# A change to a kernel

A Trainium2 kernel in Tile. Each change is traced through the code before it is run; then its result is given, and at the end why.

## The inputs

From the reference program:

~~~python
D_MODEL = 1024
BATCH = 1
SEQ = 256
DEPTH = 2
CHUNK = 64
Q_BLOCK = 128
N_MIXERS = 3
N_HEADS = 16
HEAD_DIM = D_MODEL // N_HEADS
INNER = N_HEADS * HEAD_DIM
IDX_HEADS = 8
IDX_DIM = 64
TOPK_MAX = 256
DIFF_HEADS = N_HEADS // 2
DIFF_DIM = HEAD_DIM
ROPE_THETA = 10000.0
LN_EPS = 1e-5
RMS_EPS = 1e-5
ALPHA = (2.0 * DEPTH) ** 0.25
BETA = (8.0 * DEPTH) ** -0.25
A_IN = 4 * INNER + IDX_HEADS * IDX_DIM + IDX_HEADS + IDX_DIM
B_IN = 4 * INNER
C_IN = 4 * INNER
N_MEM = 256
GRID_W = 64
EPS = 1e-6
FOURIER_GROUPS = 4
FOURIER_GROUP_DIM = D_MODEL // 8
FOURIER_WIDTH = FOURIER_GROUPS * FOURIER_GROUP_DIM
NA_HEADS = 4
NA_HEAD_DIM = D_MODEL // 8
NA_WIDTH = NA_HEADS * NA_HEAD_DIM
NA_KH = 8
NA_KW = 16
AB_IN_WIDTH = FOURIER_WIDTH + 3 * NA_WIDTH
AB_OUT_WIDTH = FOURIER_WIDTH + NA_WIDTH
CONV_WIDTH = 3
XA_HEADS = 4
XA_HEAD_DIM = D_MODEL // XA_HEADS
D_FF = 2 * D_MODEL
N_EVEN = (DEPTH + 1) // 2
N_ODD = DEPTH // 2
_drawn_inputs = setup_inputs
def setup_inputs(seed=0):
    out = dict(first_inputs(seed))
    for name, value in second_inputs(seed + 1).items():
        if name != "x":
            out[name + "_2"] = value
    return out
def setup_inputs(seed=0):
    import zlib
    import numpy as np
    out = dict(_drawn_inputs(seed))
    spreads = {}
    factors = {'rpb_2': 8.0, 'xa_norm_g_2': 3.354, 'ffn_conv_b_2': 3.534}
    for name, (base, spread) in spreads.items():
        noise = np.random.default_rng([zlib.crc32(name.encode()), seed]).standard_normal(out[name].shape)
        drawn = base * np.exp(spread * noise) if base else spread * noise
        out[name] = __import__('jax').numpy.asarray(drawn.astype(out[name].dtype))
    for name, factor in factors.items():
        out[name] = (out[name] * factor).astype(out[name].dtype)
    return out
~~~

## The kernel

This version passes the check below.

~~~python
from contextlib import ExitStack
import numpy as np
import concourse.bass as bass
import concourse.tile as tile
from concourse import mybir
from concourse._compat import with_exitstack
F32 = mybir.dt.float32
F32R = mybir.dt.float32r
AF = mybir.ActivationFunctionType
OP = mybir.AluOpType
AX = mybir.AxisListType
S = 256
D = 1024
KT = D // 128
HEADS = 16
ALPHA = 4.0 ** 0.25
NEG = -1e30
OUT_OF_REACH = -3.0e38
TAKEN = -3.3e38
COLS = {}
_n = 0
for _name, _w in (("mem", 8), ("mix0", 8), ("mix1", 8), ("xa0", 8), ("xa1", 8), ("ffn0", 8), ("ffn1", 8),
                  ("conv_c", 24), ("conv_w0", 48), ("conv_w1", 48), ("conv_b0", 16), ("conv_b1", 16)):
    COLS[_name] = (_n, _w)
    _n += _w
N_COLS = _n
@with_exitstack
def kernel_body(ctx: ExitStack, tc: tile.TileContext, I, out, dbg=None):
    nc = tc.nc
    V, A, T, G = nc.vector, nc.scalar, nc.tensor, nc.gpsimd
    const = ctx.enter_context(tc.tile_pool(name="const", bufs=1))
    hpool = ctx.enter_context(tc.tile_pool(name="hpool", bufs=1))
    big = ctx.enter_context(tc.tile_pool(name="big", bufs=11))
    wrp = ctx.enter_context(tc.tile_pool(name="wrp", bufs=3))
    whp = ctx.enter_context(tc.tile_pool(name="whp", bufs=6))
    wlp = ctx.enter_context(tc.tile_pool(name="wlp", bufs=6))
    sm = ctx.enter_context(tc.tile_pool(name="sm", bufs=3))
    tiny = ctx.enter_context(tc.tile_pool(name="tiny", bufs=6))
    psum = ctx.enter_context(tc.tile_pool(name="psum", bufs=1, space=bass.MemoryType.PSUM))
    ctx.enter_context(tc.manual_schedule(engines={mybir.EngineType.PE}))
    def b8(name, shape, dt=F32):
        return big.tile(shape, dt, tag="b8", name=name)
    def ps_proj(shape):
        return psum.tile(shape, F32, tag="pj", name="pj", bufs=4)
    def ps_logit(shape):
        return psum.tile(shape, F32, tag="lg", name="lg", bufs=2)
    def ps_trans(shape):
        return psum.tile(shape, F32, tag="tp", name="tp", bufs=1)
    def ps_out(shape):
        return psum.tile(shape, F32, tag="po", name="po", bufs=1)
    def s1(name, shape, dt=F32):
        return sm.tile(shape, dt, tag="s1", name=name, bufs=3)
    def s15(name, shape, dt=F32):
        return sm.tile(shape, dt, tag="s15", name=name, bufs=6)
    def s2(name, shape, dt=F32):
        return sm.tile(shape, dt, tag="s2", name=name, bufs=6)
    def s25(name, shape, dt=F32):
        return sm.tile(shape, dt, tag="s25", name=name, bufs=2)
    h = hpool.tile([128, 2, D], F32, name="h")
    xr = I["x"].rearrange("(t p) d -> p t d", p=128)
    def load_x(t):
        for c in range(2):
            nc.sync.dma_start(h[:, t, c * 512:c * 512 + 512], xr[:, t, c * 512:c * 512 + 512])
    load_x(0)
    ident = const.tile([128, 128], F32, name="ident")
    nc.scalar.dma_start(ident, I["ident"])
    rope = const.tile([128, 2, 2, 2, 32], F32, name="rope")
    nc.scalar.dma_start(rope, I["rope"].rearrange("(t p) a b c -> p t a b c", p=128))
    cols = const.tile([128, N_COLS], F32, name="cols")
    nc.scalar.dma_start(cols, I["cols"])
    bmask = const.tile([128, 128], F32, name="bmask")
    nc.scalar.dma_start(bmask, I["bmask"])
    half = const.tile([128, 1], F32, name="half")
    V.memset(half, -0.5)
    ones = const.tile([128, 256], F32, name="ones")
    V.memset(ones, 1.0)
    def col(name, i):
        o, w = COLS[name]
        return cols[:, o + i:o + i + 1]
    def wview(name):
        return I[name].rearrange("(k p) n -> p k n", p=128)
    loaded = {}
    hold = []
    def load(key, parts=1):
        if key is None or key in loaded:
            return
        name, k0, k, c0, c1 = key
        n = c1 - c0
        raw = wrp.tile([128, k, n], F32, tag="wr", name="wr")
        for a in range(0, k, k // parts):
            nc.sync.dma_start(raw[:, a:a + k // parts], wview(name)[:, k0 + a:k0 + a + k // parts, c0:c1])
        step = k // 2
        hs, ls = [], []
        with ExitStack() as behind:
            for ins in hold:
                behind.enter_context(tc.issue_after(ins.ins))
            for a in range(0, k, step):
                hi = whp.tile([128, step, n], F32R, tag="wh", name="wh")
                lo = wlp.tile([128, step, n], F32R, tag="wl", name="wl")
                A.activation(hi, raw[:, a:a + step], AF.Copy)
                V.tensor_tensor(lo, raw[:, a:a + step], hi.bitcast(F32), OP.subtract)
                hs.append(hi)
                ls.append(lo)
        every = slice(None)
        loaded[key] = ((lambda i, cs=every: hs[i // step][:, i % step, cs]),
                       (lambda i, cs=every: ls[i // step][:, i % step, cs]))
    def weight(key):
        load(key)
        return loaded.pop(key)
    def split(hi, lo, src):
        a = A.activation(hi, src, AF.Copy)
        return a, V.tensor_tensor(lo, src, hi.bitcast(F32), OP.subtract)
    class Unit:
        def __init__(self, cost, go, key=None, label=None):
            self.cost, self.go, self.key, self.label = cost, go, key, label
    def ahead(units, i, then):
        for u in units[i + 1:]:
            if u.key is not None:
                return load(u.key)
        load(then)
    def first_key(units):
        return next((u.key for u in units if u.key is not None), None)
    def run(units, then=None):
        for i, u in enumerate(units):
            load(u.key)
            ahead(units, i, then)
            u.go()
    def weave(main, *lanes, pace=0, window=2, then=None):
        now, seen = 0.0, {}
        pos = [[0] * len(jobs) for jobs in lanes]
        ready = [[0.0] * len(jobs) for jobs in lanes]
        last0 = [-1e9] * len(lanes)
        def due(n, j):
            jobs, at = lanes[n], pos[n]
            i = at[j]
            if i == len(jobs[j]) or (j and at[j - 1] <= i and at[j - 1] < len(jobs[j - 1])):
                return None
            if i == 0 and j >= window and at[j - window] < 2 and len(jobs[j - window]) > 1:
                return None
            f, c, d, lab = jobs[j][i]
            if lab is not None and lab not in seen:
                return None
            r = ready[n][j] + d
            if lab is not None:
                r = max(r, seen[lab] + 1500)
            if i == 0:
                r = max(r, last0[n] + pace)
            return r
        def step(force=False):
            nonlocal now
            best = None
            for n, jobs in enumerate(lanes):
                for j in range(len(jobs)):
                    r = due(n, j)
                    if r is not None and (force or r <= now):
                        key = (r,) if force else (-pos[n][j], r)
                        if best is None or key < best[0]:
                            best = (key, n, j, r)
            if best is None:
                return False
            _, n, j, r = best
            f, c, d, lab = lanes[n][j][pos[n][j]]
            f()
            now = max(now, r)
            if pos[n][j] == 0:
                last0[n] = now
            now += c
            pos[n][j] += 1
            ready[n][j] = now
            return True
        for i, u in enumerate(main):
            load(u.key)
            ahead(main, i, then)
            u.go()
            now += u.cost
            if u.label is not None:
                seen[u.label] = now
            step()
        while step(True):
            pass
    def label(units, name):
        units[-1].label = name
        return units
    def proj_t(name, n0, xT, evac):
        xh, xl = xT
        st = {}
        key = (name, 0, KT, n0, n0 + 256)
        def begin():
            st["w"] = weight(key)
            st["ps"] = ps_proj([128, 2, 256])
        def part(f, ks, lo):
            fs = slice(f * 128, f * 128 + 128)
            (wh, wl), ps = st["w"], st["ps"]
            for k in ks:
                if lo:
                    T.matmul(ps[:, f], wl(k, fs), xh[:, k], start=False, stop=(k == KT - 1))
                else:
                    T.matmul(ps[:, f], wh(k, fs), xh[:, k], start=(k == 0), stop=False)
                    T.matmul(ps[:, f], wh(k, fs), xl[:, k], start=False, stop=False)
        def unit(i):
            f, j = divmod(i, 3)
            def go():
                if i == 0:
                    begin()
                part(f, range(KT) if j == 2 else range(4 * j, 4 * j + 4), j == 2)
                if i == 5:
                    evac(st["ps"])
            return go
        return [Unit(870, unit(i), key if i == 0 else None) for i in range(6)]
    def proj_x(name, pieces, xT, evac, kc=4):
        xh, xl = xT
        c0, c1 = pieces[0][0], pieces[-1][1]
        st = {}
        def unit(k0, t, pi, j):
            a, b = pieces[pi]
            cs = slice(a - c0, b - c0)
            ts = slice(t * 128, t * 128 + 128)
            begin = t == 0 and pi == 0 and j == 0
            key = (name, k0, kc, c0, c1)
            def go():
                if begin:
                    if k0 == 0:
                        st["b"] = [[ps_proj([128, d - c]) for (c, d) in pieces] for _ in range(2)]
                    st["w"] = weight(key)
                wh, wl = st["w"]
                o = st["b"][t][pi]
                hk = kc // 2
                for k in range(kc) if j == 2 else range(j * hk, j * hk + hk):
                    if j < 2:
                        T.matmul(o, xh[:, k0 + k, ts], wh(k, cs), start=(k0 + k == 0), stop=False)
                        T.matmul(o, xl[:, k0 + k, ts], wh(k, cs), start=False, stop=False)
                    else:
                        T.matmul(o, xh[:, k0 + k, ts], wl(k, cs), start=False, stop=(k0 + k == KT - 1))
                if k0 + kc == KT and pi == len(pieces) - 1 and j == 2:
                    evac(t, st["b"][t])
            return Unit(kc * (b - a) * 0.422, go, key if begin else None)
        return [unit(k0, t, pi, j) for k0 in range(0, KT, kc) for t in range(2) for pi in range(len(pieces)) for j in range(3)]
    def proj_out(wname, xT, groups):
        xh, xl = xT
        st = {"b": {}, "w": {}}
        res = []
        for gi, k0 in enumerate(groups):
            first, end = gi == 0, gi == len(groups) - 1
            order = [(t, c) for t in range(2) for c in range(2)] if end else [(t, c) for c in range(2) for t in range(2)]
            def unit(t, c, j, k0=k0, first=first, end=end):
                ts = slice(t * 128, t * 128 + 128)
                key = (wname, k0, 4, c * 512, c * 512 + 512) if t == 0 and j == 0 else None
                def go():
                    if key:
                        st["w"][c] = weight(key)
                    if first and j == 0:
                        st["b"][t, c] = ps_proj([128, 512])
                    wh, wl = st["w"][c]
                    o = st["b"][t, c]
                    for k in range(4) if j == 2 else range(2 * j, 2 * j + 2):
                        if j == 2:
                            T.matmul(o, xh(k0 + k, ts), wl(k), start=False, stop=(end and k == 3))
                        else:
                            T.matmul(o, xh(k0 + k, ts), wh(k), start=(first and k == 0), stop=False)
                            T.matmul(o, xl(k0 + k, ts), wh(k), start=False, stop=False)
                return Unit(860, go, key)
            res.append([unit(t, c, j) for t, c in order for j in range(3)])
        return res, st["b"]
    def power(var):
        r = tiny.tile([128, 1], F32, name="rstd")
        G.tensor_tensor(r, var, half, OP.pow)
        return r
    def sumsq(src, ssq, c):
        junk = s2("junk", [128, 512])
        return A.activation(junk, src[:, c * 512:c * 512 + 512], AF.Square, scale=1.0 / 32.0, accum_out=ssq[:, c:c + 1])
    def rms_r(ssq):
        v = tiny.tile([128, 1], F32, name="ms")
        V.tensor_scalar(v, ssq[:, 0:1], ssq[:, 1:2], 1e-6, op0=OP.add, op1=OP.add)
        return power(v)
    def trans_half(xT, s, t, q, gname):
        xh, xl = xT
        ts = slice(t * 128, t * 128 + 128)
        ps = ps_logit([128, 4, 128])
        for i in range(4):
            k = 4 * q + i
            T.transpose(ps[:, i], s[:, k * 128:k * 128 + 128], ident)
        if gname is None:
            ks = slice(4 * q, 4 * q + 4)
            ends = split(xh[:, ks, ts], xl[:, ks, ts], ps)
        else:
            for i in range(4):
                k = 4 * q + i
                a = A.activation(xh[:, k, ts], ps[:, i], AF.Copy, scale=col(gname, k))
                v = V.scalar_tensor_tensor(xl[:, k, ts], ps[:, i], col(gname, k), xh[:, k, ts].bitcast(F32),
                                           op0=OP.mult, op1=OP.subtract)
            ends = (a, v)
        return ends
    def new_xT():
        return b8("xh", [128, KT, 256], F32R), b8("xl", [128, KT, 256], F32R)
    def add_rms(bank, t, gname=None):
        ssq = tiny.tile([128, 2], F32, name="ssq")
        for c in range(2):
            cs = slice(c * 512, c * 512 + 512)
            V.tensor_tensor(h[:, t, cs], bank[t, c], h[:, t, cs], OP.add)
            q = sumsq(h[:, t], ssq, c)
        return rms_r(ssq), q
    def scaled(dst, src, r):
        for c in range(2):
            cs = slice(c * 512, c * 512 + 512)
            i = V.tensor_scalar(dst[:, cs], src[:, cs], r, None, op0=OP.mult)
        return i
    def add_ln(bank, t, layer, gb):
        st = tiny.tile([128, 2, 6], F32, name="bnst")
        for c in range(2):
            cs = slice(c * 512, c * 512 + 512)
            V.scalar_tensor_tensor(h[:, t, cs], h[:, t, cs], ALPHA, bank[t, c], op0=OP.mult, op1=OP.add)
            V.bn_stats(st[:, c], h[:, t, cs])
        mv = tiny.tile([128, 2], F32, name="mv")
        V.bn_aggr(mv, st)
        ve = tiny.tile([128, 1], F32, name="ms")
        V.tensor_scalar(ve, mv[:, 1:2], 1e-5, None, op0=OP.add)
        r = power(ve)
        for c in range(2):
            cs = slice(c * 512, c * 512 + 512)
            V.scalar_tensor_tensor(h[:, t, cs], h[:, t, cs], mv[:, 0:1], gb[:, 0, cs], op0=OP.subtract, op1=OP.mult)
            i = V.scalar_tensor_tensor(h[:, t, cs], h[:, t, cs], r, gb[:, 1, cs], op0=OP.mult, op1=OP.add)
        return i
    def ln_params(layer):
        gb = b8("lngb", [128, 2, D])
        for i, nm in enumerate(("ln_g", "ln_b")):
            src = I[nm]
            nc.scalar.dma_start(gb[:, i], bass.AP(tensor=src.tensor, offset=src.offset + layer * D, ap=[[0, 128], [1, D]]))
        return gb
    def boundary(last, bank, gname, fill, then, ln=None):
        xT = new_xT()
        gb = ln_params(ln) if ln is not None else None
        xn = b8("xn", [128, 2, D]) if gname is not None else None
        src = {}
        nxt, then = then, first_key(fill) or then
        def norm(t):
            if ln is not None:
                i = add_ln(bank, t, ln, gb)
                if gname is None:
                    src[t] = h[:, t]
                    return [i]
                ssq = tiny.tile([128, 2], F32, name="ssq")
                for c in range(2):
                    q = sumsq(h[:, t], ssq, c)
                r = rms_r(ssq)
            else:
                r, q = add_rms(bank, t)
            src[t] = xn[:, t]
            return [scaled(xn[:, t], h[:, t], r), q]
        def transposes(t):
            for q in range(2):
                ends = trans_half(xT, src[t], t, q, gname)
            return ends
        run(last[:6], then)
        hold[:] = norm(0)
        if ln is None:
            run(last[6:10])
            transposes(0)
            run(last[10:])
            hold[:] = norm(1)
            cut = min(5, len(fill))
            run(fill[:cut], first_key(fill[cut:]) or nxt)
        else:
            run(last[6:])
            hold[:] = norm(1)
            first, cut = len(fill) // 3, (5 * len(fill)) // 6
            run(fill[:first], first_key(fill[first:]) or nxt)
            transposes(0)
            run(fill[first:cut], first_key(fill[cut:]) or nxt)
        ends = transposes(1)
        run(fill[cut:], nxt)
        hold[:] = ends
        return xT
    def dump(n):
        if dbg is not None and dbg == n:
            nc.sync.dma_start(out.rearrange("(t p) d -> p t d", p=128), h)
            return True
        return False
    KV = {}
    def memory():
        mem = b8("mem", [128, 2, D])
        nc.sync.dma_start(mem, I["mem"].rearrange("(t p) d -> p t d", p=128))
        xT = KV["m"] = (b8("mh", [128, KT, 256], F32R), b8("ml", [128, KT, 256], F32R))
        steps = []
        for t in range(2):
            ssq = tiny.tile([128, 2], F32, name="ssq")
            for c in range(2):
                sumsq(mem[:, t], ssq, c)
            s = mem[:, t]
            scaled(s, s, rms_r(ssq))
            for q in range(2):
                steps.append((lambda s=s, t=t, q=q: trans_half(xT, s, t, q, "mem"), 450, 14000 if not steps else 4000, None))
        return steps
    def kv_units(layer):
        w = f"xa_wkv{layer}"
        def lazily(us, part, nm, shape):
            f = us[0].go
            def first():
                KV[layer, part] = b8(nm, shape)
                f()
            us[0].go = first
            return us
        us = []
        for i in range(4):
            def evac(ps, i=i):
                A.activation(KV[layer, "k"][:, 2 * i:2 * i + 2], ps, AF.Copy)
            us.append(proj_t(w, i * 256, KV["m"], evac))
        lazily(us[0], "k", "kmT", [128, KT, 256])
        vs = []
        for i in range(4):
            def evac(t, bk, i=i):
                A.activation(KV[layer, "v"][:, t, i * 256:i * 256 + 256], bk[0], AF.Copy)
            vs.append(proj_x(w, [(D + i * 256, D + i * 256 + 256)], KV["m"], evac, kc=KT))
        lazily(vs[0], "v", "vm", [128, 2, D])
        return us + vs
    filler = []
    def fill(n):
        return sum((filler.pop(0) for _ in range(min(n, len(filler)))), [])
    def rotate(dst, ps, t, nh):
        v = ps.rearrange("p (h a d) -> p h a d", a=2, d=32)
        tmp = s2("ropet", [128, nh, 2, 32])
        c = rope[:, t, 0][:, None].to_broadcast([128, nh, 2, 32])
        s = rope[:, t, 1][:, None].to_broadcast([128, nh, 2, 32])
        d = dst.rearrange("p (h a d) -> p h a d", a=2, d=32)
        V.tensor_tensor(d, v, c, OP.mult)
        V.tensor_tensor(tmp, v[:, :, ::-1], s, OP.mult)
        V.tensor_tensor(d, d, tmp, OP.add)
    def heads_T(dstT, f0, src, t, nf):
        ps = ps_trans([128, nf, 128])
        for i in range(nf):
            T.transpose(ps[:, i], src[:, i * 128:i * 128 + 128], ident)
        A.activation(dstT[:, f0:f0 + nf, t * 128:t * 128 + 128], ps, AF.Copy)
    SEGS = ((0, 0, 128), (1, 128, 256))
    def head_steps(weights_of, qT, kT, v, sg, gate, oh, ol):
        st = {}
        def logits(hd):
            pb, f = (hd % 2) * 64, hd // 2
            ps = ps_logit([128, 384])
            T.matmul(ps[:, 0:128], qT[pb:pb + 64, f, 0:128], kT[pb:pb + 64, f, 0:128], start=True, stop=True)
            T.matmul(ps[:, 128:384], qT[pb:pb + 64, f, 128:256], kT[pb:pb + 64, f, 0:256], start=True, stop=True)
            st["P", hd] = weights_of(ps)
        def trans(hd):
            P = st.pop(("P", hd))
            pt_ps = ps_trans([128, 384])
            for i in range(3):
                T.transpose(pt_ps[:, i * 128:i * 128 + 128], P[:, i * 128:i * 128 + 128], ident)
            pt = st["pt", hd] = s15("pt", [128, 384])
            A.activation(pt, pt_ps, AF.Copy)
        def values(hd):
            pt = st.pop(("pt", hd))
            if hd % 2 == 0:
                st["po"] = ps_out([128, 256])
            po = st["po"]
            pb, f = (hd % 2) * 64, hd // 2
            hs = slice(hd * 64, hd * 64 + 64)
            T.matmul(po[pb:pb + 64, 0:256], v[:, 0, hs], pt[:, 0:256], start=True, stop=False)
            T.matmul(po[pb:pb + 64, 128:256], v[:, 1, hs], pt[:, 256:384], start=False, stop=True)
            if hd % 2 == 1:
                og = s1("og", [128, 256])
                if gate == 1.0:
                    V.tensor_tensor(og, po, sg[:, f], OP.mult)
                else:
                    V.scalar_tensor_tensor(og, po, gate, sg[:, f], op0=OP.mult, op1=OP.mult)
                split(oh[:, f], ol[:, f], og)
        return logits, trans, values
    def chains(steps, heads, after, after_v, costs, wait):
        logits, trans, values = steps
        return [[(lambda i=i: logits(i), costs[0], 0, after(i)), (lambda i=i: trans(i), costs[1], wait, None),
                 (lambda i=i: values(i), costs[2], 2500, after_v(i))] for i in range(heads)]
    def layer_a(xT):
        w = "w_in_a"
        qiT = b8("qiT", [128, 4, 256])
        kiT = s1("kiT", [128, 256])
        wi = const.tile([128, 2, 8], F32, name="wi")
        irots = {}
        def idx_evac(t, bk):
            raw = s25("iraw", [128, 584])
            A.activation(raw[:, :292], bk[0], AF.Copy)
            A.activation(raw[:, 292:], bk[1], AF.Copy)
            V.tensor_scalar(wi[:, t], raw[:, 512:520], 8.0 ** -0.5, None, op0=OP.mult)
            rot = irots[t] = s25("irot", [128, 640])
            rotate(rot[:, :512], raw[:, :512], t, 8)
            rotate(rot[:, 512:576], raw[:, 520:584], t, 1)
            V.tensor_copy(rot[:, 576:640], rot[:, 512:576])
        def idx_T(t):
            heads_T(qiT, 0, irots[t][:, :512], t, 4)
            heads_T(kiT[:, None], 0, irots[t][:, 512:640], t, 1)
        mask = const.tile([128, 384], F32, name="amask")
        acc = mask
        def score(hd):
            pb, f = (hd % 2) * 64, hd // 2
            ps = ps_logit([128, 384])
            for t, o, n in SEGS:
                T.matmul(ps[:, o:o + n], qiT[pb:pb + 64, f, t * 128:t * 128 + 128], kiT[pb:pb + 64, 0:n], start=True, stop=True)
            rel = s15("lgs", [128, 384])
            A.activation(rel, ps, AF.Relu, scale=0.125)
            for t, o, n in SEGS:
                if hd == 0:
                    V.tensor_scalar(acc[:, o:o + n], rel[:, o:o + n], wi[:, t, 0:1], None, op0=OP.mult)
                else:
                    V.scalar_tensor_tensor(acc[:, o:o + n], rel[:, o:o + n], wi[:, t, hd:hd + 1], acc[:, o:o + n],
                                           op0=OP.mult, op1=OP.add)
            if hd == 7:
                V.memset(acc[0:64, 64:128], OUT_OF_REACH)
                V.memset(acc[0:64, 128 + 192:128 + 256], OUT_OF_REACH)
                for r in range(8):
                    for t, o, n in SEGS:
                        m8 = tiny.tile([128, 8], F32, name="m8")
                        V.max(m8, acc[:, o:o + n])
                        V.match_replace(acc[:, o:o + n], m8, acc[:, o:o + n], TAKEN)
                V.tensor_scalar(mask, acc, TAKEN, NEG, op0=OP.is_gt, op1=OP.mult)
        qT = b8("qT", [128, KT, 256])
        kT = b8("kT", [128, KT, 256])
        v = b8("v", [128, 2, D])
        sg = b8("sg", [128, KT, 256])
        oh = b8("oh", [128, KT, 256], F32R)
        ol = b8("ol", [128, KT, 256], F32R)
        rots = {}
        def qk_half(nm, base, c):
            def evac(t, bk):
                rot = rots[nm, c, t] = s2("rot", [128, 512])
                rotate(rot, bk[0], t, 8)
            return proj_x(w, [(base + c * 512, base + c * 512 + 512)], xT, evac)
        def qk_T(nm, c, units):
            dst = qT if nm == "q" else kT
            tr = [Unit(440, lambda t=t: heads_T(dst, 4 * c, rots.pop((nm, c, t)), t, 4)) for t in range(2)]
            return units[:6] + [tr[0]] + units[6:8] + label([tr[1]], (nm, c)) + units[8:]
        def v_half(c):
            def evac(t, bk):
                A.activation(v[:, t, c * 512:c * 512 + 512], bk[0], AF.Copy)
            return proj_x(w, [(2048 + c * 512, 2048 + c * 512 + 512)], xT, evac)
        def g_piece(i):
            def evac(ps):
                e = s2("sige", [128, 2, 256])
                A.activation(e, ps, AF.Tanh, scale=0.5)
                V.scalar_tensor_tensor(sg[:, 2 * i:2 * i + 2], e, 1.0, ps, op0=OP.add, op1=OP.mult)
            return label(proj_t(w, 3072 + i * 256, xT, evac), ("g", i))
        def weights_of(ps):
            lg = s15("lgs", [128, 384])
            mx = tiny.tile([128, 2], F32, name="mx")
            for t, o, n in SEGS:
                V.tensor_tensor_reduce(out=lg[:, o:o + n], in0=ps[:, o:o + n], in1=mask[:, o:o + n], scale=1.0,
                                       scalar=-3e38, op0=OP.add, op1=OP.max, accum_out=mx[:, t:t + 1])
            nm = tiny.tile([128, 2], F32, name="nm")
            V.tensor_scalar(nm, mx, -0.125, None, op0=OP.mult)
            P = s15("P", [128, 384])
            sums = tiny.tile([128, 2], F32, name="sums")
            for t, o, n in SEGS:
                A.activation(P[:, o:o + n], lg[:, o:o + n], AF.Exp, bias=nm[:, t:t + 1], scale=0.125,
                             accum_out=sums[:, t:t + 1])
            rec = tiny.tile([128, 2], F32, name="rec")
            V.reciprocal(rec, sums)
            for t, o, n in SEGS:
                V.tensor_scalar(P[:, o:o + n], P[:, o:o + n], rec[:, t:t + 1], None, op0=OP.mult)
            return P
        early = g_piece(0) + g_piece(1) + v_half(0) + qk_half("k", 1024, 0) + qk_T("k", 0, qk_half("q", 0, 0))
        idx = proj_x(w, [(4096, 4388), (4388, 4680)], xT, idx_evac, kc=2)
        for t in range(2):
            for q in range(2):
                trans_half(xT, h[:, t], t, q, None)
            run(idx[6 * t:6 * t + 6], first_key(idx[12:]))
        run(idx[12:], first_key(early))
        jobs = [[(lambda t=t: idx_T(t), 550, 5500 + 1000 * t, None)] for t in range(2)] + [[(lambda i=i: score(i), 650, 1500 if i == 0 else 0, None)] for i in range(8)]
        weave(early, jobs, then=(w, 0, 4, 1536, 2048))
        groups, bank = proj_out("w_out_a", (lambda k, ts: oh[:, k, ts], lambda k, ts: ol[:, k, ts]), (0, 4))
        jobs = chains(head_steps(weights_of, qT, kT, v, sg, 0.5, oh, ol), HEADS,
                      lambda i: ("q", i // 8), lambda i: ("g", i // 4) if i >= 8 else None, (650, 330, 350), 6500)
        main = (qk_T("q", 0, qk_half("k", 1024, 1)) + qk_T("k", 1, qk_half("q", 0, 1)) + qk_T("q", 1, v_half(1))
                + g_piece(2) + g_piece(3))
        mem = memory()
        filler.extend(kv_units(0))
        main += fill(2) + groups[0]
        weave(main, jobs, [mem], pace=3700, window=3, then=first_key(groups[1]))
        return groups[1], bank
    def layer_b(xT):
        w = "w_in_b"
        qT = b8("qT", [128, KT, 256])
        kT = b8("kT", [128, KT, 256])
        v = b8("v", [128, 2, D])
        sg = b8("sg", [128, KT, 256])
        oh = b8("oh", [128, KT, 256], F32R)
        ol = b8("ol", [128, KT, 256], F32R)
        def qk_piece(nm, i):
            dst, base = (qT, 0) if nm == "q" else (kT, 1024)
            def evac(ps):
                A.activation(dst[:, 2 * i:2 * i + 2], ps, AF.Copy)
            return label(proj_t(w, base + i * 256, xT, evac), (nm, i))
        def v_half(c):
            def evac(t, bk):
                A.activation(v[:, t, c * 512:c * 512 + 512], bk[0], AF.Copy)
            return proj_x(w, [(2048 + c * 512, 2048 + c * 512 + 512)], xT, evac)
        def g_piece(i):
            def evac(ps):
                e = s2("sige", [128, 2, 256])
                A.activation(e, ps, AF.Sigmoid)
                V.tensor_tensor(sg[:, 2 * i:2 * i + 2], ps, e, OP.mult)
            return label(proj_t(w, 3072 + i * 256, xT, evac), ("g", i))
        def weights_of(ps):
            for o in (0, 256):
                V.tensor_tensor(ps[:, o:o + 128], ps[:, o:o + 128], bmask, OP.add)
            beta = s15("P", [128, 384])
            u = s15("lgs", [128, 384])
            A.activation(u, ps, AF.Sigmoid, scale=-0.125)
            A.activation(beta, ps, AF.Sigmoid, scale=0.125)
            for t, o, n in SEGS:
                r = u[:, o:o + n][:, ::-1]
                V.tensor_tensor_scan(r, r, ones[:, :n], 1.0, OP.mult, OP.mult)
            for t, o, n in SEGS:
                V.tensor_tensor(beta[:, o:o + n - 1], beta[:, o:o + n - 1], u[:, o + 1:o + n], OP.mult)
            return beta
        groups, bank = proj_out("w_out_b", (lambda k, ts: oh[:, k, ts], lambda k, ts: ol[:, k, ts]), (0, 4))
        jobs = chains(head_steps(weights_of, qT, kT, v, sg, 1.0, oh, ol), HEADS,
                      lambda i: ("q", i // 4), lambda i: ("g", i // 4), (650, 330, 350), 6500)
        main = qk_piece("k", 0) + qk_piece("q", 0) + v_half(0)
        main += qk_piece("k", 1) + qk_piece("q", 1) + g_piece(0) + g_piece(1)
        main += qk_piece("k", 2) + qk_piece("q", 2) + qk_piece("k", 3) + qk_piece("q", 3)
        main += v_half(1) + g_piece(2) + g_piece(3) + groups[0]
        weave(main, jobs, pace=3700, window=3, then=first_key(groups[1]))
        return groups[1], bank
    def softmax(ps, scale, bias=None):
        mx = tiny.tile([128, 2], F32, name="mx")
        if bias is not None:
            lg = s2("lg2", [128, 2, 256])
            V.scalar_tensor_tensor(lg, ps, scale, bias, op0=OP.mult, op1=OP.add)
            scale = 1.0
        else:
            lg = ps
        V.tensor_reduce(mx, lg, AX.X, OP.max)
        nm = tiny.tile([128, 2], F32, name="nm")
        V.tensor_scalar(nm, mx, -scale, None, op0=OP.mult)
        P = s2("P2", [128, 2, 256])
        sums = tiny.tile([128, 2], F32, name="sums")
        for t in range(2):
            A.activation(P[:, t], lg[:, t], AF.Exp, bias=nm[:, t:t + 1], scale=scale, accum_out=sums[:, t:t + 1])
        rec = tiny.tile([128, 2], F32, name="rec")
        V.reciprocal(rec, sums)
        for t in range(2):
            V.tensor_scalar(P[:, t], P[:, t], rec[:, t:t + 1], None, op0=OP.mult)
        return P
    def trans_P(P):
        pt_ps = ps_trans([128, 2, 256])
        for t in range(2):
            for k in range(2):
                T.transpose(pt_ps[:, k, t * 128:t * 128 + 128], P[:, t, k * 128:k * 128 + 128], ident)
        pt = s2("pt2", [128, 2, 256])
        A.activation(pt, pt_ps, AF.Copy)
        return pt
    def mix0(xT):
        w = "w_in_ab"
        dft_s = b8("dft_s", [128, 2, 2, 256])
        nc.scalar.dma_start(dft_s, I["dft_s"].rearrange("a (t p) s -> p a t s", p=128))
        dft_d = s1("dft_d", [128, 2, 128])
        nc.scalar.dma_start(dft_d, I["dft_d"].rearrange("a p d -> p a d"))
        oh = b8("oh", [128, KT, 256], F32R)
        ol = b8("ol", [128, KT, 256], F32R)
        qk = b8("naqk", [128, 8, 256])
        zv = b8("zv", [128, 8, 256])
        zf = zv[:, 0:4]
        v = zv[:, 4:8].rearrange("p (t a) b -> p t (a b)", t=2)
        st = {}
        biases = {}
        def load_bias(hd):
            biases[hd] = s2("nab", [128, 2, 256])
            nc.sync.dma_start(biases[hd], I["na_bias"][hd].rearrange("(t p) k -> p t k", p=128))
        load_bias(0)
        load_bias(1)
        def qk_piece(i):
            def evac(ps):
                A.activation(qk[:, 2 * i:2 * i + 2], ps, AF.Copy)
            return label(proj_t(w, 512 + i * 256, xT, evac), ("qk", i))
        def z_piece(i):
            def evac(ps):
                A.activation(zf[:, 2 * i:2 * i + 2], ps, AF.Copy)
            return label(proj_t(w, i * 256, xT, evac), ("z", i))
        def v_all():
            def evac(t, bk):
                A.activation(v[:, t], bk[0], AF.Copy)
            return label(proj_x(w, [(1536, 2048)], xT, evac), "v")
        def logits(hd):
            ps = ps_logit([128, 2, 256])
            for t in range(2):
                T.matmul(ps[:, t], qk[:, hd, t * 128:t * 128 + 128], qk[:, 4 + hd], start=True, stop=True)
            st["P", hd] = softmax(ps, 128.0 ** -0.5, biases.pop(hd))
            if hd < 2:
                load_bias(hd + 2)
        def trans(hd):
            st["pt", hd] = trans_P(st.pop(("P", hd)))
        def values(hd):
            pt = st.pop(("pt", hd))
            po = ps_out([128, 256])
            for k in range(2):
                T.matmul(po, v[:, k, hd * 128:hd * 128 + 128], pt[:, k], start=(k == 0), stop=(k == 1))
            og = s1("og", [128, 256])
            V.tensor_copy(og, po)
            split(oh[:, 4 + hd], ol[:, 4 + hd], og)
        def four1(g):
            z = st["z", g] = s2("zcs", [128, 2, 256])
            ps = ps_logit([128, 2, 256])
            for t in range(2):
                T.matmul(ps[:, t], zf[:, g, t * 128:t * 128 + 128], dft_d.rearrange("p a d -> p (a d)"), start=True, stop=True)
            A.activation(z, ps, AF.Copy)
        def four2(g):
            z = st.pop(("z", g))
            po = ps_out([128, 256])
            n = 0
            for t in range(2):
                for a in range(2):
                    T.matmul(po, z[:, t, a * 128:a * 128 + 128], dft_s[:, a, t], start=(n == 0), stop=(n == 3))
                    n += 1
            og = s1("og", [128, 256])
            V.tensor_scalar(og, po, float((256.0 * 128.0) ** -0.5), None, op0=OP.mult)
            split(oh[:, g], ol[:, g], og)
        groups, bank = proj_out("w_out_ab", (lambda k, ts: oh[:, k, ts], lambda k, ts: ol[:, k, ts]), (4, 0))
        jobs = chains((logits, trans, values), 4, lambda i: ("qk", 2 + i // 2), lambda i: "v", (860, 440, 860), 5500)
        fourier = [[(lambda g=g: four1(g), 860, 0, ("z", 1)), (lambda g=g: four2(g), 1720, 1500, None)] for g in range(4)]
        main = qk_piece(0) + qk_piece(2) + v_all() + qk_piece(1) + qk_piece(3) + z_piece(0) + z_piece(1) + groups[0]
        weave(main, jobs, fourier, then=first_key(groups[1]))
        return groups[1], bank
    def conv3(dst, src, w0, w1, w2, b=None):
        if b is None:
            V.tensor_scalar(dst, src, w1, None, op0=OP.mult)
        else:
            V.tensor_scalar(dst, src, w1, b, op0=OP.mult, op1=OP.add)
        V.scalar_tensor_tensor(dst[:, 1:256], src[:, 0:255], w0, dst[:, 1:256], op0=OP.mult, op1=OP.add)
        V.scalar_tensor_tensor(dst[:, 0:255], src[:, 1:256], w2, dst[:, 0:255], op0=OP.mult, op1=OP.add)
    def mix1(xT):
        w = "w_in_c"
        oh = b8("oh", [128, KT, 256], F32R)
        ol = b8("ol", [128, KT, 256], F32R)
        cs, ys = {}, {}
        units = []
        def piece(i):
            def gate_c(ps):
                cs[i] = s2("gc", [128, 2, 256])
                A.activation(cs[i], ps, AF.Copy)
            def conv(ps):
                c = cs.pop(i)
                y = ys[i] = s2("cy", [128, 2, 256])
                V.tensor_tensor(c, ps, c, OP.mult)
                for j in range(2):
                    f = 2 * i + j
                    conv3(y[:, j], c[:, j], col("conv_c", f), col("conv_c", 8 + f), col("conv_c", 16 + f))
            def gate_b(ps):
                y = ys.pop(i)
                V.tensor_tensor(y, ps, y, OP.mult)
                split(oh[:, 2 * i:2 * i + 2], ol[:, 2 * i:2 * i + 2], y)
            return proj_t(w, 1024 + i * 256, xT, gate_c) + proj_t(w, 2048 + i * 256, xT, conv) + proj_t(w, i * 256, xT, gate_b)
        for i in range(4):
            units += piece(i)
        groups, bank = proj_out("w_out_c", (lambda k, ts: oh[:, k, ts], lambda k, ts: ol[:, k, ts]), (0, 4))
        run(units + groups[0], first_key(groups[1]))
        return groups[1], bank
    def cross(layer, xT):
        w = f"xa_wq{layer}"
        kT, v = KV[layer, "k"], KV[layer, "v"]
        qT = b8("qT", [128, KT, 256])
        oh = b8("oh", [128, KT, 256], F32R)
        ol = b8("ol", [128, KT, 256], F32R)
        st = {}
        def q_piece(hd):
            def evac(ps):
                A.activation(qT[:, 2 * hd:2 * hd + 2], ps, AF.Copy)
            return label(proj_t(w, hd * 256, xT, evac), hd)
        def logits(hd):
            ps = ps_logit([128, 2, 256])
            for t in range(2):
                for k in range(2):
                    T.matmul(ps[:, t], qT[:, 2 * hd + k, t * 128:t * 128 + 128], kT[:, 2 * hd + k], start=(k == 0), stop=(k == 1))
            st["P", hd] = softmax(ps, 1.0 / 16.0)
        def trans(hd):
            st["pt", hd] = trans_P(st.pop(("P", hd)))
        def values(hd):
            pt = st.pop(("pt", hd))
            po = ps_out([128, 2, 256])
            for j in range(2):
                for k in range(2):
                    T.matmul(po[:, j], v[:, k, hd * 256 + j * 128:hd * 256 + j * 128 + 128], pt[:, k], start=(k == 0), stop=(k == 1))
            og = s2("og2", [128, 2, 256])
            V.tensor_copy(og, po)
            split(oh[:, 2 * hd:2 * hd + 2], ol[:, 2 * hd:2 * hd + 2], og)
        groups, bank = proj_out(f"xa_wo{layer}", (lambda k, ts: oh[:, k, ts], lambda k, ts: ol[:, k, ts]), (0, 4))
        jobs = chains((logits, trans, values), 4, lambda i: i, lambda i: None, (1720, 440, 1720), 5000)
        weave(q_piece(0) + q_piece(1) + q_piece(2) + q_piece(3) + groups[0], jobs, then=first_key(groups[1]))
        return groups[1], bank
    def ffn(layer, xT):
        w = f"ffn_w_up{layer}"
        hid = [[b8("hh", [128, KT, 256], F32R), b8("hl", [128, KT, 256], F32R)] for _ in range(2)]
        ys = {}
        units = []
        def piece(i):
            def conv(ps):
                y = ys[i] = s2("cy", [128, 2, 256])
                for j in range(2):
                    f = 2 * i + j
                    conv3(y[:, j], ps[:, j], col(f"conv_w{layer}", f), col(f"conv_w{layer}", 16 + f),
                          col(f"conv_w{layer}", 32 + f), col(f"conv_b{layer}", f))
                A.activation(y, y, AF.Gelu)
            def gate(ps):
                y = ys.pop(i)
                V.tensor_tensor(y, ps, y, OP.mult)
                hh, hl = hid[i // 4]
                s = slice(2 * i % 8, 2 * i % 8 + 2)
                split(hh[:, s], hl[:, s], y)
            return proj_t(w, 2048 + i * 256, xT, conv) + proj_t(w, i * 256, xT, gate)
        for i in range(8):
            units += piece(i)
        groups, bank = proj_out(f"ffn_w_down{layer}",
                                (lambda k, ts: hid[k // 8][0][:, k % 8, ts], lambda k, ts: hid[k // 8][1][:, k % 8, ts]),
                                (0, 4, 8, 12))
        for g in groups[:-1]:
            units += g
        run(units, first_key(groups[-1]))
        return groups[-1], bank
    def final(last, bank):
        fg = b8("fg", [128, D])
        src = I["final_g"]
        nc.scalar.dma_start(fg, bass.AP(tensor=src.tensor, offset=src.offset, ap=[[0, 128], [1, D]]))
        o = out.rearrange("(t p) d -> p t d", p=128)
        ys = b8("ys", [128, 2, D])
        for t in range(2):
            run(last[6 * t:6 * t + 6])
            r, _ = add_rms(bank, t)
            for c in range(2):
                cs = slice(c * 512, c * 512 + 512)
                V.scalar_tensor_tensor(ys[:, t, cs], h[:, t, cs], r, fg[:, cs], op0=OP.mult, op1=OP.mult)
                nc.sync.dma_start(o[:, t, cs], ys[:, t, cs])
    xT = new_xT()
    load(("w_in_a", 0, 2, 4096, 4680), 2)
    load_x(1)
    last, bank = layer_a(xT)
    xT = boundary(last, bank, None, fill(2), ("w_in_b", 0, KT, 1024, 1280), ln=0)
    if dump(1):
        return
    last, bank = layer_b(xT)
    xT = boundary(last, bank, "mix0", fill(3), ("w_in_ab", 0, KT, 512, 768), ln=1)
    if dump(2):
        return
    last, bank = mix0(xT)
    filler.extend(kv_units(1))
    xT = boundary(last, bank, "xa0", fill(2), ("xa_wq0", 0, KT, 0, 256))
    if dump(3):
        return
    last, bank = cross(0, xT)
    xT = boundary(last, bank, "ffn0", fill(2), ("ffn_w_up0", 0, KT, 2048, 2304))
    if dump(4):
        return
    last, bank = ffn(0, xT)
    xT = boundary(last, bank, "mix1", fill(2), ("w_in_c", 0, KT, 1024, 1280))
    if dump(5):
        return
    last, bank = mix1(xT)
    xT = boundary(last, bank, "xa1", fill(8), ("xa_wq1", 0, KT, 0, 256))
    if dump(6):
        return
    last, bank = cross(1, xT)
    xT = boundary(last, bank, "ffn1", [], ("ffn_w_up1", 0, KT, 2048, 2304))
    if dump(7):
        return
    last, bank = ffn(1, xT)
    final(last, bank)
def _constants():
    f = np.float32
    inv = (f(1.0) / (f(10000.0) ** (np.arange(0, 64, 2, dtype=f) / f(64)))).astype(f)
    ang = np.arange(S, dtype=f)[:, None] * inv[None, :]
    c, s = np.cos(ang), np.sin(ang)
    rope = np.stack([np.stack([c, c], 1), np.stack([-s, s], 1)], 1).astype(f)
    ns, nd = np.arange(S), np.arange(128)
    ps = 2.0 * np.pi * ((ns[:, None] * ns[None, :]) % S) / S
    pd = 2.0 * np.pi * ((nd[:, None] * nd[None, :]) % 128) / 128
    dft_s = np.stack([np.cos(ps), np.sin(ps)]).astype(f)
    dft_d = np.stack([np.cos(pd), -np.sin(pd)]).astype(f)
    q = np.arange(128)
    bmask = np.where(q[None, :] < q[:, None], f(0), f(NEG)).astype(f)
    i, cq = np.arange(S)[:, None] // 64, np.arange(S)[:, None] % 64
    r, ck = np.arange(S)[None, :] // 64, np.arange(S)[None, :] % 64
    start = np.clip(cq - 8, 0, 48)
    inside = (ck >= start) & (ck < start + 16)
    place = np.where(inside, (r - i + 7) * 32 + (ck - cq + 15), 31)
    return {"ident": np.eye(128, dtype=f), "rope": rope, "dft_s": dft_s, "dft_d": dft_d, "bmask": bmask}, place
def _arrays(inputs):
    a = {k: np.asarray(v) for k, v in inputs.items()}
    consts, place = _constants()
    per = lambda v: v.reshape(-1, 128).T
    parts = [a["mem_norm_g_2"], a["mix_norm_g_2"][0], a["mix_norm_g_2"][1], a["xa_norm_g_2"][0], a["xa_norm_g_2"][1],
             a["ffn_norm_g_2"][0], a["ffn_norm_g_2"][1], a["conv_c_2"][0], a["ffn_conv_w_2"][0], a["ffn_conv_w_2"][1],
             a["ffn_conv_b_2"][0], a["ffn_conv_b_2"][1]]
    d = {
        "x": a["x"][0], "mem": a["mem_2"][0],
        "w_in_a": a["w_in_a"][0], "w_out_a": a["w_out_a"][0], "w_in_b": a["w_in_b"][0], "w_out_b": a["w_out_b"][0],
        "ln_g": a["ln_g"], "ln_b": a["ln_b"],
        "w_in_ab": a["w_in_ab_2"][0], "w_out_ab": a["w_out_ab_2"][0], "w_in_c": a["w_in_c_2"][0], "w_out_c": a["w_out_c_2"][0],
        "final_g": a["final_norm_g_2"],
        "cols": np.concatenate([per(p) for p in parts], axis=1),
        "na_bias": np.pad(a["rpb_2"][0], ((0, 0), (0, 0), (0, 1)), constant_values=NEG).reshape(4, -1)[:, place],
    }
    for i in range(2):
        for n in ("xa_wq", "xa_wkv", "xa_wo", "ffn_w_up", "ffn_w_down"):
            d[f"{n}{i}"] = a[f"{n}_2"][i]
    d.update(consts)
    return {k: np.ascontiguousarray(v) for k, v in d.items()}
def kernel(**inputs):
    import concourse.bacc as _bacc
    from concourse.bass_utils import run_bass_kernel_spmd as _run
    nc = _bacc.Bacc("TRN2", target_bir_lowering=False, num_devices=1)
    arrays = {f"in_{k}_dram": v for k, v in _arrays(inputs).items()}
    ins = {k[3:-5]: nc.dram_tensor(k, v.shape, mybir.dt.from_np(v.dtype), kind="ExternalInput").ap()
           for k, v in arrays.items()}
    out = nc.dram_tensor("out_0_dram", (S, D), F32, kind="ExternalOutput").ap()
    with tile.TileContext(nc) as tc:
        kernel_body(tc, ins, out)
    r = _run(nc, [arrays], core_ids=[0])
    return r.results[0]["out_0_dram"].reshape(1, S, D)
~~~

## The check

Each version is built for the chip and then run in the instruction-level simulator with its race detector on. The run must end, and the outputs must be finite and agree with the reference within bounds. A version can fail by a data race, a semaphore race, a deadlock, NaN or inf, wrong values, a read of memory that it has not written, or a refusal by the build. The simulator fills memory that was never written with NaN and refuses most reads of bytes that still belong to an earlier tile. Tile gives a tile its slot at its first write; tiles of one tag take their slots in the order in which the code first writes them, while other ready work may be reordered; a deadlock over slots is found when the kernel is built. The race detector takes semaphore waits and drains, with what follows from them, as order. Queue order serves between TensorE's matmuls and transposes, except in the row-tile case below; on another engine it does not order a compute instruction's write after an earlier compute instruction's read, whatever the distance. It also counts as data races, when nothing orders them, two engines on one PSUM bank and 32-partition quadrant, reads included; two matmuls from different row tiles of one tiling mode into one bank and quadrant; and two Pool instructions in which different Q7 cores both read or both write the same 16 partitions, the cores being counted from each operand's start partition. A wait on an engine's compute instruction covers its earlier compute instructions. Most reads of SBUF or PSUM bytes last written under another tensor's name are refused, padding included.

## Change 1, to the kernel above

~~~diff
--- before.py
+++ after.py
@@ -388,7 +388,7 @@
             s = mem[:, t]
             scaled(s, s, rms_r(ssq))
             for q in range(2):
-                steps.append((lambda s=s, t=t, q=q: trans_half(xT, s, t, q, "mem"), 450, 14000 if not steps else 4000, None))
+                steps.append((lambda s=s, t=t, q=q: trans_half(xT, s, t, q, "mem"), 450, 30000 if not steps else 5000, None))
         return steps
     def kv_units(layer):
         w = f"xa_wkv{layer}"
@@ -481,9 +481,11 @@
             rotate(rot[:, :512], raw[:, :512], t, 8)
             rotate(rot[:, 512:576], raw[:, 520:584], t, 1)
             V.tensor_copy(rot[:, 576:640], rot[:, 512:576])
-        def idx_T(t):
-            heads_T(qiT, 0, irots[t][:, :512], t, 4)
-            heads_T(kiT[:, None], 0, irots[t][:, 512:640], t, 1)
+        def idx_T(t, part):
+            if part == 0:
+                heads_T(qiT, 0, irots[t][:, :512], t, 4)
+            else:
+                heads_T(kiT[:, None], 0, irots[t][:, 512:640], t, 1)
         mask = const.tile([128, 384], F32, name="amask")
         acc = mask
         def score(hd):
@@ -559,7 +561,7 @@
                 trans_half(xT, h[:, t], t, q, None)
             run(idx[6 * t:6 * t + 6], first_key(idx[12:]))
         run(idx[12:], first_key(early))
-        jobs = [[(lambda t=t: idx_T(t), 550, 5500 + 1000 * t, None)] for t in range(2)] + [[(lambda i=i: score(i), 650, 1500 if i == 0 else 0, None)] for i in range(8)]
+        jobs = [[(lambda t=t: idx_T(t, 0), 440, 4500 + 1500 * t, None), (lambda t=t: idx_T(t, 1), 110, 1000, None)] for t in range(2)] + [[(lambda i=i: score(i), 650, 1500 if i == 0 else 0, None)] for i in range(8)]
         weave(early, jobs, then=(w, 0, 4, 1536, 2048))
         groups, bank = proj_out("w_out_a", (lambda k, ts: oh[:, k, ts], lambda k, ts: ol[:, k, ts]), (0, 4))
         jobs = chains(head_steps(weights_of, qT, kT, v, sg, 0.5, oh, ol), HEADS,
@@ -646,7 +648,7 @@
         return pt
     def mix0(xT):
         w = "w_in_ab"
-        dft_s = b8("dft_s", [128, 2, 2, 256])
+        dft_s = b8("dft_s", [128, 2, 2, 129])
         nc.scalar.dma_start(dft_s, I["dft_s"].rearrange("a (t p) s -> p a t s", p=128))
         dft_d = s1("dft_d", [128, 2, 128])
         nc.scalar.dma_start(dft_d, I["dft_d"].rearrange("a p d -> p a d"))
@@ -700,18 +702,21 @@
             A.activation(z, ps, AF.Copy)
         def four2(g):
             z = st.pop(("z", g))
-            po = ps_out([128, 256])
-            n = 0
-            for t in range(2):
-                for a in range(2):
-                    T.matmul(po, z[:, t, a * 128:a * 128 + 128], dft_s[:, a, t], start=(n == 0), stop=(n == 3))
-                    n += 1
+            po = ps_out([128, 2, 256])
+            for a in range(2):
+                for t in range(2):
+                    T.matmul(po[:, a, 0:129], z[:, t, a * 128:a * 128 + 128], dft_s[:, a, t], start=(t == 0), stop=(t == 1))
             og = s1("og", [128, 256])
-            V.tensor_scalar(og, po, float((256.0 * 128.0) ** -0.5), None, op0=OP.mult)
+            scale = float((256.0 * 128.0) ** -0.5)
+            odd = s1("odd", [128, 127])
+            V.tensor_scalar(odd, po[:, 1, 1:128], scale, None, op0=OP.mult)
+            V.scalar_tensor_tensor(og[:, 1:128], po[:, 0, 1:128], scale, odd, op0=OP.mult, op1=OP.add)
+            V.scalar_tensor_tensor(og[:, 129:256][:, ::-1], po[:, 0, 1:128], scale, odd, op0=OP.mult, op1=OP.subtract)
+            V.tensor_scalar(og[:, 0:129:128], po[:, 0, 0:129:128], scale, None, op0=OP.mult)
             split(oh[:, g], ol[:, g], og)
         groups, bank = proj_out("w_out_ab", (lambda k, ts: oh[:, k, ts], lambda k, ts: ol[:, k, ts]), (4, 0))
         jobs = chains((logits, trans, values), 4, lambda i: ("qk", 2 + i // 2), lambda i: "v", (860, 440, 860), 5500)
-        fourier = [[(lambda g=g: four1(g), 860, 0, ("z", 1)), (lambda g=g: four2(g), 1720, 1500, None)] for g in range(4)]
+        fourier = [[(lambda g=g: four1(g), 860, 0, ("z", 1)), (lambda g=g: four2(g), 870, 1500, None)] for g in range(4)]
         main = qk_piece(0) + qk_piece(2) + v_all() + qk_piece(1) + qk_piece(3) + z_piece(0) + z_piece(1) + groups[0]
         weave(main, jobs, fourier, then=first_key(groups[1]))
         return groups[1], bank
@@ -821,8 +826,11 @@
             r, _ = add_rms(bank, t)
             for c in range(2):
                 cs = slice(c * 512, c * 512 + 512)
-                V.scalar_tensor_tensor(ys[:, t, cs], h[:, t, cs], r, fg[:, cs], op0=OP.mult, op1=OP.mult)
-                nc.sync.dma_start(o[:, t, cs], ys[:, t, cs])
+                V.tensor_tensor(ys[:, t, cs], h[:, t, cs], fg[:, cs], OP.mult)
+            V.tensor_scalar(ys[:, t, :512], ys[:, t, :512], r, None, op0=OP.mult)
+            nc.sync.dma_start(o[:, t, :512], ys[:, t, :512])
+            A.activation(ys[:, t, 512:], ys[:, t, 512:], AF.Copy, scale=r)
+            nc.scalar.dma_start(o[:, t, 512:], ys[:, t, 512:])
     xT = new_xT()
     load(("w_in_a", 0, 2, 4096, 4680), 2)
     load_x(1)
@@ -866,7 +874,7 @@
     ns, nd = np.arange(S), np.arange(128)
     ps = 2.0 * np.pi * ((ns[:, None] * ns[None, :]) % S) / S
     pd = 2.0 * np.pi * ((nd[:, None] * nd[None, :]) % 128) / 128
-    dft_s = np.stack([np.cos(ps), np.sin(ps)]).astype(f)
+    dft_s = np.stack([np.cos(ps), np.sin(ps)])[:, :, :129].astype(f)
     dft_d = np.stack([np.cos(pd), -np.sin(pd)]).astype(f)
     q = np.arange(128)
     bmask = np.where(q[None, :] < q[:, None], f(0), f(NEG)).astype(f)
~~~

### Trace

**1. The hunks, in order.**
- `memory()`: job delays go from 14000/4000 to 30000/5000. This moves the PE position of the four `trans_half` calls that write `mh`/`ml` (tag b8).
- `idx_T(t, part)`: the index transposes are split into `qiT` (part 0) and `kiT` (part 1). PSUM tag tp.
- `jobs` of the first weave in `layer_a`: the first two jobs have length 2, with new costs.
- `mix0`: `dft_s` becomes `[128, 2, 2, 129]`.
- `four2`: `po` is `[128, 2, 256]`, each half gets 129 columns, a new `odd` uses tag s1, and `og` is written in three pieces. Its weave cost is 870.
- `final`: multiply by `fg` first, then by `r` on VectorE and ScalarE halves; one store goes to the scalar queue.
- `_constants`: `dft_s` is cut to 129 columns.

**2. Are the memory transposes still issued before `kv_units(0)` reads `mh`?** They carry no label, so only `now` decides. The main list before `fill(2)` is three blocks of 14 units (864 each, transposes 440), then 12 gate units of 870. By hand:
- ("q",0) is seen at 7795. Head 0 logits run at 9523, head 1 at 13630, head 2 at 18067, head 3 at 22006, head 4 at 26793.
- In block 3, `now`=30386 gives `trans(3)` (key -1). At 31580 head 5 has r=30493 and memory has r=30000, both at position 0, so memory step 0 runs. Its next r is 37030.
- At 37257 memory step 1 has key -1 against head 6's 0 and runs; next r is 42707.
- At 42935 step 2 runs, next r 48385.
- At 49065, the fifth unit of `g_piece(2)`, step 3 runs.

Seven main units remain before `fill(2)`. All of `mh`/`ml` is written before the first read. Closed by those counts.

**3. Does the later first write of `mh` starve tag b8 (11 slots)?** `oh`/`ol` are now first written in `values(1)`, at 24384, before `mh`. The tiles are `xh, xl, qiT, sg, v, kT, mem, qT, oh, ol, mh`: 11. `ml` is the twelfth and takes the slot of `qiT`. Its last readers are the `score` matmuls, all issued in the first weave. `kmT` then takes the slot of `mem`, whose last transposes precede it on PE. No cycle.

**4. Can `score(0)` run before `kiT` is complete?** `due` blocks stage i only while `at[j-1] <= i`, so `score(0)` (j=2) needs just position 1 in job 1, plus `at[0] >= 2` from window 2. That gate alone would allow a score before `idx_T(1, 1)`. Trips:
- Units end at 870 … 4350, then 5220: job 0 stage 0 (r=4500) runs, `now`=5660, part 1 ready at 6660.
- 6530: `idx_T(0,1)` is not due; `idx_T(1,0)` (r=6000) runs, `now`=6970, its part 1 ready at 7970.
- 7840: `idx_T(0,1)` (6660) runs, `now`=7950. `score(0)` was blocked here by `at[0]`=1.
- 8820: `idx_T(1,1)` (7970) has key -1 and `score(0)` has key 0, so `idx_T(1,1)` runs.
- After the next unit `score(0)` runs.

So `kiT[:, 0:256]` and both halves of `qiT` are written first. The margin is 850, but these times are plain Python numbers and repeat on every build. Both parts use `ps_trans`, whose one buffer passes between them after each ScalarE copy. Later scores have length 1 and stay in order.

**5. `dft_s` and its DMA.** The DRAM array is (2, 256, 129), since `[:, :, :129]` precedes `ascontiguousarray`. The rearranged source is `[128, 2, 2, 129]`, equal to the tile. Source a stride is 256·129 = 2·(128·129), so a and t form one regular step. Rows of 516 bytes are contiguous. The only reader is `four2`, with `dft_s[:, a, t]` of 129 columns.

**6. `four2` matmuls.** `po` is 2·256·4 = 2048 bytes, exactly one bank, and the tag already takes that size in `cross`. Do the two `start` flags harm each other? The Trainium skill's PSUM page says a first matmul clears the written bits of the whole bank, not the data, and that only groups open together are harmed. The loop is `for a` outside `for t`, so the a=0 group closes with t=1 before a=1 starts. Data of half 0 stays. The moving operand has 129 fp32 columns, below 512; the Trainium skill states no evenness rule for plain fp32.

**7. The algebra.** With C[s]=Σ z_cos·cos and D[s]=Σ z_sin·sin, the old output was C[s]+D[s]. C[256-s]=C[s] and D[256-s]=-D[s]. Columns 1..127 receive C·scale + `odd`, correct. `og[:, 129:256][:, ::-1]` at k names column 255-k; the source index is s=k+1, so 256-s=255-k, correct, with subtract giving C·scale − `odd`. Columns 0 and 128 are taken by `0:129:128` on both sides, two elements; D there is 0 or about 1e-16 times the data. Columns written: 127+127+2=256, so `split` reads nothing unwritten. PSUM reads stay within 0..128 of half 0 and 1..127 of half 1, all written.

**8. Operand legality.** Each `scalar_tensor_tensor` takes one PSUM tensor and one SBUF tensor, within the one-PSUM-input limit. A reversed output view is already used by the scan in `layer_b`. The three writes of `og` are disjoint and in SBUF.

**9. Can `odd` deadlock tag s1 (3 slots)?** `dft_d` holds one until `four1(3)`. In `four2(1)`, `odd` needs the slot of the former `odd`, freed after two VectorE instructions; `og` needs the former `og`, freed by its `split` on ScalarE and VectorE. Neither waits for a later PE instruction or for the new tiles. 1 + 1 + 1 = 3 suffices. `values` needs only `og`. The 127-column tile fits the existing 1 KiB slot.

**10. Order in the mix0 weave.** The Fourier jobs wait for ("z", 1), whatever the cost. `four2(g)` follows `four1(g)` in one job. Window 2 keeps few `zcs` live in the six s2 slots. `while step(True)` drains everything before `groups[1]` reads `oh[:, 0:4]`; `groups[0]` reads only rows 4..7, and the four heads become due well before the z pieces end, independent of this cost.

**11. `final`.** `ys` gets h·fg for both halves, then each half is scaled in place by `r`: (h·fg)·r, the same product up to rounding. `AF.Copy` with a per-partition `scale` already serves `trans_half`. ScalarE reads the half VectorE wrote, and each store reads the half just scaled; these are tracked tile accesses, so waits are generated across engines and into the DMA queues. Both output halves are stored for both t. The b8 tiles are unchanged in number.

**12. Weighing.** No fault was found. The riskiest new access is `score(0)` reading `kiT[:, 0:256]`; it is closed by `key = (r,) if force else (-pos[n][j], r)`, which picks `idx_T(1, 1)` at 8820. Next is `fill(2)` reading `mh`, closed by seven spare units. Residual risk lies in builder treatment of the 129-column operand or the stepped slice. The forecast is that the version passes.

Verdict before the run: it passes the check (chance of passing: 91 in 100).

### Result

The version deadlocked.

~~~text
DeadlockException: Deadlock detected!
Tile irot_310 (needed by I-312, InstTensorTensor from kernel.py::424) is waiting for a slot of tag 's25' of pool 'sm' (bufs=2); all of that tag's slots are held by iraw_306, irot_284.
Tile wh_607 (needed by I-609, InstActivation from kernel.py::100) is waiting for a slot of tag 'wh' (without tag= or offset=, a tile's tag is its name) of pool 'whp' (bufs=6); all of that tag's slots are held by wh_322, wh_326, wh_390, wh_394, wh_485, wh_489.
Tile wr_721 (needed by I-722, InstDMACopy from kernel.py::91) is waiting for a slot of tag 'wr' (without tag= or offset=, a tile's tag is its name) of pool 'wrp' (bufs=3); all of that tag's slots are held by wr_605, wr_641, wr_677.
If the tiles on a line above must be live at the same time, raise bufs= for their tag or give some of them another tag.
  line 916, in kernel: with tile.TileContext(nc) as tc:
~~~

## Trying a fix

The first line shows a circle over tag `s25`, which has two slots. `irot_310`, the second row tile's rotated copy, is to be written by `rotate`; `iraw_306` holds one slot as its source and `irot_284`, the first row tile's copy, holds the other. `irot_284` is read by both parts of `idx_T(0, ...)`. The weave issues part 0 at 5220, then `idx_T(1, 0)` at 6530, because part 1 is due only at 6660. PE keeps that order, so `idx_T(1, 0)` waits for `irot_310`, which waits for `idx_T(0, 1)` behind it. Splitting the job set this off; step 4 lists the order but does not check tag `s25`. The `wh` and `wr` lines likely follow from the stuck PE. Job 1 must start after both parts of job 0; `window=1` enforces this without more SBUF.

~~~diff
--- before.py
+++ after.py
@@ -563,5 +563,5 @@
         run(idx[12:], first_key(early))
         jobs = [[(lambda t=t: idx_T(t, 0), 440, 4500 + 1500 * t, None), (lambda t=t: idx_T(t, 1), 110, 1000, None)] for t in range(2)] + [[(lambda i=i: score(i), 650, 1500 if i == 0 else 0, None)] for i in range(8)]
-        weave(early, jobs, then=(w, 0, 4, 1536, 2048))
+        weave(early, jobs, window=1, then=(w, 0, 4, 1536, 2048))
         groups, bank = proj_out("w_out_a", (lambda k, ts: oh[:, k, ts], lambda k, ts: ol[:, k, ts]), (0, 4))
         jobs = chains(head_steps(weights_of, qT, kT, v, sg, 0.5, oh, ol), HEADS,
~~~

With `window=1`, `due` holds job 1 until job 0 stands at 2, and `score(0)` until job 1 does. The order becomes `idx_T(0, 1)` at 7400, `idx_T(1, 0)` at 8380, `idx_T(1, 1)` at 10560 and `score(0)` at 11540. Scores are single-stage, so they pass freely and finish within `v_half(0)`. No tile or byte is added. What remains is a fault hidden later, in the b8 order around `mh` or in `four2`; both recounts look sound. Chance of passing: 87 in 100.

The patched version passed the check.

The run confirms that the deadlock is gone and that no later fault stops this version in the check; it was not run on a chip. The patch cures the fault and keeps the split. It gives up starting t=1's part 0 between t=0's two parts. `bufs=3` in `s25` is another place to mend; whether SBUF has room was not tested. No run tested the Fourier, memory or `final` hunk alone.

## Why change 1 failed

With TensorE under `manual_schedule`, the last TensorE reader of a slot's old tile must be issued before the first TensorE reader of the tile that takes the slot. This follows from the fixed TensorE order, the check's rule that a tile takes its slot at its first write, and the release of a tile, which depends on all its accesses. Before the change, `idx_T(t)` was one stage, so both reads of the first row tile's copy came first.

On a chip. The build stops while the instructions are being ordered, so no program exists and nothing reaches a chip.

The trace in hindsight. Step 4 missed the fault. It computed the fatal order exactly: "6530: `idx_T(0,1)` is not due; `idx_T(1,0)` (r=6000) runs". It then used that order only to ask whether `score(0)` could read an incomplete `kiT`. It followed `ps_trans` and never asked where the t=1 `irot` gets its slot.

Step 1 had already left out tag s25, although the split changes how long `irots[t]` lives. `return sm.tile(shape, dt, tag="s25", name=name, bufs=2)`, with `raw = s25("iraw", [128, 584])` and `rot = irots[t] = s25("irot", [128, 640])`, shows four tiles passing through two slots. Setting those lines beside the order in step 4 gives the cycle before the run.

Step 12 repeated the gap by naming the `kiT` read as the riskiest access. The memory timing, the Fourier halving and the `final` edit, which steps 2, 3 and 5 to 11 closed, also stand in the patched version, which passed.

To carry over. When a job is split into stages that `weave` may interleave on a manually ordered engine, list the tiles each stage reads. Check that the last reader on that engine of a slot's old tile is issued before that engine's first reader of the tile that takes the slot, input tags such as s25 included.
